# A change to a kernel

A Trainium2 kernel in Tile. Each change is traced through the code before it is run; then its result is given, and at the end why.

## The inputs

From the reference program:

~~~python
D_MODEL = 2048
BATCH = 1
SEQ = 256
DEPTH = 2
N_META = 16
N_MIXERS = 2
N_RWKV = (DEPTH + 1) // 2
N_GLA = DEPTH // 2
D_FF = 4 * D_MODEL
NORM_EPS = 1e-6
RW_HEAD = 64
RW_HEADS = D_MODEL // RW_HEAD
RW_DECAY_LORA = 96
RW_AAA_LORA = 96
RW_MV_LORA = 64
RW_GATE_LORA = 256
RW_GN_EPS = 64e-5
GLA_HEADS = 4
GLA_DK = D_MODEL // 2
GLA_DV = D_MODEL
GLA_HK = GLA_DK // GLA_HEADS
GLA_HV = GLA_DV // GLA_HEADS
GLA_GATE_LORA = 16
GLA_TAU = 16.0
GLA_CHUNK = 64
GLA_HEAD_EPS = 1e-5
GLA_IN = 2 * GLA_DK + 2 * GLA_DV + GLA_GATE_LORA
kernel_name = 'meta_rwkv7_gla_sqrelu_hybrid'
_drawn_inputs = setup_inputs
def setup_inputs(seed: int = 0) -> dict:
    key = jax.random.key(seed)
    ks = iter(jax.random.split(key, 48))
    f32 = jnp.float32
    D = D_MODEL
    def nrm(shape, scale):
        return jax.random.normal(next(ks), shape, f32) * scale
    def unif(shape, lo, hi):
        return jax.random.uniform(next(ks), shape, f32, lo, hi)
    return {
        'x': nrm((BATCH, SEQ, D), 1.0),
        'meta': nrm((N_META, D), 1.0),
        'norm_mix': 1.0 + nrm((DEPTH, D), 0.05),
        'norm_mlp': 1.0 + nrm((DEPTH, D), 0.05),
        'norm_f': 1.0 + nrm((D,), 0.05),
        'mlp_w1': nrm((DEPTH, D, D_FF), D ** -0.5),
        'mlp_w2': nrm((DEPTH, D_FF, D), D_FF ** -0.5),
        'rw_mix': unif((N_RWKV, 6, D), 0.0, 1.0),
        'rw_w_rkv': nrm((N_RWKV, 3, D, D), D ** -0.5),
        'rw_w0': unif((N_RWKV, D), -6.0, -0.5),
        'rw_w1': nrm((N_RWKV, D, RW_DECAY_LORA), D ** -0.5),
        'rw_w2': nrm((N_RWKV, RW_DECAY_LORA, D), 0.5 * RW_DECAY_LORA ** -0.5),
        'rw_a0': nrm((N_RWKV, D), 0.1),
        'rw_a1': nrm((N_RWKV, D, RW_AAA_LORA), D ** -0.5),
        'rw_a2': nrm((N_RWKV, RW_AAA_LORA, D), RW_AAA_LORA ** -0.5),
        'rw_v0': nrm((N_RWKV - 1, D), 0.1),
        'rw_v1': nrm((N_RWKV - 1, D, RW_MV_LORA), D ** -0.5),
        'rw_v2': nrm((N_RWKV - 1, RW_MV_LORA, D), RW_MV_LORA ** -0.5),
        'rw_g1': nrm((N_RWKV, D, RW_GATE_LORA), D ** -0.5),
        'rw_g2': nrm((N_RWKV, RW_GATE_LORA, D), RW_GATE_LORA ** -0.5),
        'rw_k_k': 0.85 + nrm((N_RWKV, D), 0.05),
        'rw_k_a': 1.0 + nrm((N_RWKV, D), 0.05),
        'rw_r_k': nrm((N_RWKV, RW_HEADS, RW_HEAD), 0.1),
        'rw_ln_w': 1.0 + nrm((N_RWKV, D), 0.05),
        'rw_ln_b': nrm((N_RWKV, D), 0.01),
        'rw_w_o': nrm((N_RWKV, D, D), D ** -0.5),
        'gla_w_in': nrm((N_GLA, D, GLA_IN), D ** -0.5),
        'gla_w_a2': nrm((N_GLA, GLA_GATE_LORA, GLA_DK), GLA_GATE_LORA ** -0.5),
        'gla_b_a': nrm((N_GLA, GLA_DK), 0.1),
        'gla_gn_w': 1.0 + nrm((N_GLA, GLA_DV), 0.05),
        'gla_w_o': nrm((N_GLA, GLA_DV, D), GLA_DV ** -0.5),
    }
def setup_inputs(seed=0):
    import zlib
    import numpy as np
    out = dict(_drawn_inputs(seed))
    spreads = {}
    factors = {'rw_w1': 3.741, 'rw_w2': 3.787, 'rw_ln_b': 8.0, 'gla_b_a': 3.003, 'gla_gn_w': 3.212}
    for name, (base, spread) in spreads.items():
        noise = np.random.default_rng([zlib.crc32(name.encode()), seed]).standard_normal(out[name].shape)
        drawn = base * np.exp(spread * noise) if base else spread * noise
        out[name] = __import__('jax').numpy.asarray(drawn.astype(out[name].dtype))
    for name, factor in factors.items():
        out[name] = (out[name] * factor).astype(out[name].dtype)
    return out
~~~

## The kernel

This version passes the check below. Parts that the changes do not touch are left out, as marked.

~~~python
from contextlib import ExitStack
import numpy as np
import concourse.bass as bass
import concourse.tile as tile
from concourse import mybir
from concourse._compat import with_exitstack
F32 = mybir.dt.float32
F32R = mybir.dt.float32r
AF = mybir.ActivationFunctionType
ALU = mybir.AluOpType
AX = mybir.AxisListType
PSUM = bass.MemoryType.PSUM
DRAM = bass.MemoryType.DRAM
P = 128
D = 2048
KT = D // P
NMETA = 16
SEQ = 256
T = NMETA + SEQ
TQ = 320
FF = 4 * D
NHB = FF // D
HEAD = 64
NG = 4
C = 64
NC4 = 4
DECAY = float(np.exp(-0.5))
NORM_EPS = 1e-6
GN_EPS = 64e-5
HK = 256
HV = 512
GH = 4
TAU = 16.0
HEAD_EPS = 1e-5
VEC = ["norm_mix0", "norm_mix1", "norm_mlp0", "norm_mlp1", "norm_f", "mix0", "mix1", "mix2", "mix3",
       "mix4", "mix5", "w0", "a0", "k_k", "k_a", "r_k", "ln_w", "ln_b", "gn_w"]
VI = {n: i for i, n in enumerate(VEC)}
class Kern:
    def __init__(self, ctx, tc, ap):
        self.ctx, self.tc, self.nc, self.ap = ctx, tc, tc.nc, ap
        self.cp = ctx.enter_context(tc.tile_pool(name="cp", bufs=1))
        self.wp = ctx.enter_context(tc.tile_pool(name="wp", bufs=1))
        self.ps = ctx.enter_context(tc.tile_pool(name="ps", bufs=1, space=PSUM))
        self.dp = ctx.enter_context(tc.tile_pool(name="dp", bufs=1, space=DRAM))
        self.uid = 0
        self.hp = ctx.enter_context(tc.tile_pool(name="hp", bufs=1))
        self.xp = ctx.enter_context(tc.tile_pool(name="xp", bufs=1))
        self.raw_bufs, self.hi_bufs = 3, 2
        self.split_parts = 1
    def nm(self, s):
        self.uid += 1
        return f"{s}_{self.uid}"
    def t(self, pool, shape, tag, bufs=1, dt=F32):
        return pool.tile(shape, dt, tag=tag, bufs=bufs, name=self.nm(tag))
    def xs(self, pool):
        if pool is not self.xp:
            return [self.t(pool, [P, 2, T], "x", KT, F32R) for _ in range(KT)]
        pairs = [self.t(pool, [P, 4, T], "x", KT // 2, F32R) for _ in range(KT // 2)]
        return [p[:, 2 * i : 2 * i + 2] for p in pairs for i in range(2)]
    def pt(self, tag, bufs):
        return self.ps.tile([P, 512], F32, tag=tag, bufs=bufs, name=self.nm(tag))
    def pj(self):
        return self.pt("pj", 2)
    def pm(self):
        return self.pt("pm", 1)
    def ptr(self):
        return self.pt("pt", 2)
    def pry(self):
        return self.pt("pry", 1)
    def pu(self):
        return self.pt("pu", 2)
    def vec(self, name, j):
        c = VI[name] * KT + j
        return self.vecs[:, c : c + 1]
    def consts(self):
# ... lines 76 to 87 left out
        self.b_a = self.vecs[:, len(VEC) * KT :]
        self.omka = self.t(self.cp, [P, KT], "omka")
        c = VI["k_a"] * KT
        nc.vector.tensor_scalar(out=self.omka, in0=self.vecs[:, c : c + KT], scalar1=-1.0, scalar2=1.0,
                                op0=ALU.mult, op1=ALU.add)
        self.tiny = self.t(self.cp, [P, 1], "tiny")
# ... lines 94 to 99 left out
    def wload(self, src, prio=2000):
        nc = self.nc
        with self.tc.high_priority(offset=prio) if prio else ExitStack():
            raw = self.t(self.wp, [P, 1024], "raw", self.raw_bufs)
            w = src.shape[-1]
            nc.sync.dma_start(raw[:, :w], src)
            hi = self.t(self.wp, [P, 1024], "hi", self.hi_bufs, F32R)
            lo = self.t(self.wp, [P, 1024], "lo", self.hi_bufs, F32R)
            n = w // self.split_parts
            for i in range(self.split_parts):
                h = slice(i * n, i * n + n)
                nc.scalar.copy(hi[:, h], raw[:, h])
                nc.vector.tensor_tensor(out=lo[:, h], in0=raw[:, h], in1=hi[:, h].bitcast(F32), op=ALU.subtract)
        return hi, lo
    def mm3(self, out, hi, lo, ws, xh, xl, first, last):
        nc = self.nc
        nc.tensor.matmul(out, hi[:, ws], xh, start=first, stop=False)
        nc.tensor.matmul(out, hi[:, ws], xl, start=False, stop=False)
        nc.tensor.matmul(out, lo[:, ws], xh, start=False, stop=last)
    def mms(self, hi, lo, ops, first, last):
        nc = self.nc
        for i, p in [(i, p) for i in range(len(ops)) for p in (0, 1)] + [(i, 2) for i in range(len(ops))]:
            out, ws, x = ops[i]
            nc.tensor.matmul(out, (hi, hi, lo)[p][:, ws], x[:, p % 2], start=first(i) and p == 0, stop=last(i) and p == 2)
            yield
    def proj(self, srcs, x, n, off=0, bank=None):
        ps = bank() if bank else self.pj()
        nk = 8 * len(srcs)
        for i, s in enumerate(srcs):
            hi, lo = self.wload(s)
            ops = [(ps[:, :n], slice(j * P, (j + 1) * P), x[8 * i + j][:, :, off : off + n]) for j in range(8)]
            for _ in self.mms(hi, lo, ops, lambda j: i + j == 0, lambda j: 8 * i + j == nk - 1):
                pass
        return ps[:, :n]
    def projw(self, srcs, x, off=0):
        nc = self.nc
        ps = self.pj()
        wide = ps.rearrange("p (a t) -> p a t", a=2)
        nk = 8 * len(srcs)
        for i, s in enumerate(srcs):
            hi, lo = self.wload(s)
            for j in range(8):
                kt = 8 * i + j
                ws = slice(j * P, (j + 1) * P)
                nc.tensor.matmul(wide, hi[:, ws], x[kt][:, :, off : off + SEQ], start=kt == 0, stop=False)
                nc.tensor.matmul(ps[:, :SEQ], lo[:, ws], x[kt][:, 0, off : off + SEQ], start=False, stop=kt == nk - 1)
        return ps[:, :SEQ], ps[:, SEQ:]
    def joined(self, pool, halves):
        nc = self.nc
        a, b = halves
        c = self.t(pool, [P, SEQ], "cj", 2)
        nc.scalar.copy(c, b)
        nc.vector.tensor_tensor(out=c, in0=a, in1=c, op=ALU.add)
        return c
    def addto(self, h, halves):
        for a in halves:
            self.nc.vector.tensor_tensor(out=h, in0=a, in1=h, op=ALU.add)
    def proj32(self, srcs, x, n):
        nc = self.nc
        ps = self.pj()
        for i, s in enumerate(srcs):
            with self.tc.high_priority(offset=2000):
                raw = self.t(self.wp, [P, 1024], "raw", self.raw_bufs)
                nc.sync.dma_start(raw, s)
            for j in range(8):
                kt = 8 * i + j
                nc.tensor.matmul(ps[:, :n], raw[:, j * P : (j + 1) * P], x(kt), start=kt == 0, stop=kt == 8 * len(srcs) - 1)
        return ps[:, :n]
    def rstd_from(self, pool, ss, n, scale, eps, tag, bufs=1):
        nc = self.nc
        r = self.t(pool, [P, n], tag, bufs)
        nc.scalar.activation(r, ss, AF.Ln, scale=scale, bias=self.eps[eps])
        nc.scalar.activation(r, r, AF.Exp, scale=-0.5)
        return r
    def prep(self, tmp, kt, h, gname, xt, acc, n):
        nc = self.nc
        g = self.vec(gname, kt)
        nc.scalar.mul(xt[:, 0, :n], h, g)
        nc.vector.scalar_tensor_tensor(out=xt[:, 1, :n], in0=h, scalar=g, in1=xt[:, 0, :n].bitcast(F32),
                                       op0=ALU.mult, op1=ALU.subtract)
        self.sqacc(tmp, kt, h, acc, n)
    def sqacc(self, tmp, kt, h, acc, n, bufs=1):
        nc = self.nc
        if kt == 0:
            nc.scalar.activation(acc[:, :n], h, AF.Square)
        else:
            sq = self.t(tmp, [P, T], "sq", bufs)
            nc.scalar.activation(sq[:, :n], h, AF.Square)
            nc.vector.tensor_tensor(out=acc[:, :n], in0=acc[:, :n], in1=sq[:, :n], op=ALU.add)
    def accstd(self, pool, acc, n, tag="acc", bufs=1):
        ss = self.pm()
        self.nc.tensor.matmul(ss[:, :n], self.ones, acc[:, :n], start=True, stop=True)
        return self.rstd_from(pool, ss[:, :n], n, 1.0 / D, NORM_EPS, tag, bufs)
    def mlp(self, layer, x, rstd, hres, off, done):
        nc, tc, ap = self.nc, self.tc, self.ap
        n = T - off
        w1, w2 = ap[f"mlp_w1_{layer}"], ap[f"mlp_w2_{layer}"]
        with ExitStack() as es:
            hp = es.enter_context(tc.tile_pool(name=f"hid{layer}", bufs=1, side="right", reuse_waits="tile"))
            def up(b):
                hid = []
                for f in range(KT):
                    src = [w1[b * KT + f, i] for i in range(2)]
                    ps = self.joined(hp, self.projw(src, x)) if n == SEQ else self.proj(src, x, n)
                    z = self.t(hp, [P, T], "z", 2)[:, :n]
                    nc.vector.scalar_tensor_tensor(out=z, in0=ps, scalar=0.0, in1=rstd, op0=ALU.max, op1=ALU.mult)
# ... lines 206 to 212 left out
            def down(b, hid):
                for f in range(KT):
                    src = [w2[f, 2 * b + i] for i in range(2)]
                    self.addto(hres[:, f, off:], self.projw(src, hid) if n == SEQ else [self.proj(src, hid, n)])
                    if b == NHB - 1:
                        done(f)
# ... lines 219 to 224 left out
    def rwkv(self, done):
        nc, tc, ap = self.nc, self.tc, self.ap
        tt = lambda o, a, b, op=ALU.mult: nc.vector.tensor_tensor(out=o, in0=a, in1=b, op=op)
        outer = ExitStack()
        rp = outer.enter_context(tc.tile_pool(name="rw", bufs=1, reuse_waits="tile"))
# ... lines 230 to 232 left out
        rr = [self.t(rp, [P, T], f"r{i}") for i in range(KT)]
        WC = self.t(rp, [P, KT, NC4], "WC")
        early = ExitStack()
        ep = early.enter_context(tc.tile_pool(name="early", bufs=1, side="right", reuse_waits="tile"))
        early2 = ExitStack()
        e2 = early2.enter_context(tc.tile_pool(name="early2", bufs=1, side="right", reuse_waits="tile"))
# ... lines 239 to 249 left out
        for kt in range(0, KT, 2):
# ... lines 251 to 254 left out
        ss = self.pm()[:, :T]
# ... lines 256 to 258 left out
        def mixed(o, kt, i):
            nc.vector.scalar_tensor_tensor(out=o, in0=d[:, kt], scalar=self.vec(f"mix{i}", kt), in1=hnp[:, kt, 1:],
                                           op0=ALU.mult, op1=ALU.add)
        def hl(mt, xm):
            nc.scalar.copy(mt[:, 0], xm)
            tt(mt[:, 1], xm, mt[:, 0].bitcast(F32), ALU.subtract)
        def mix1(i, mt, kt):
            xm = self.t(e2, [P, T], "xm", 2)
            mixed(xm, kt, i)
            hl(mt, xm)
        def mix(i, pool):
            out = [self.t(pool, [P, 2, T], "x", KT, F32R) for _ in range(KT)]
            for kt in range(KT):
                mix1(i, out[kt], kt)
            return out
        def mix32(i, pool):
            x = [self.t(pool, [P, 2, T], "x", KT) for _ in range(KT // 2)]
            for kt in range(KT):
                mixed(x[kt // 2][:, kt % 2], kt, i)
            return lambda kt: x[kt // 2][:, kt % 2]
        wr, wk, wv = (ap[f"w_rkv{i}"] for i in range(3))
        lw = ap["lora1"]
        pair = lambda w, f: [w[f, 0], w[f, 1]]
        NR = KT // 2
# ... lines 283 to 288 left out
        for kt in range(KT):
# ... lines 290 to 295 left out
            hl(xr[kt], xm)
            hi, lo = self.wload(ap["w_r0"][kt], 0)
            for _ in self.mms(hi, lo, [(pss[f], slice(f * P, f * P + P), xr[kt]) for f in range(NR)],
                              lambda f: kt == 0, lambda f: kt == KT - 1):
                pass
        for kt in range(KT):
            tt(d[:, kt], hnp[:, kt, :T], hnp[:, kt, 1:], ALU.subtract)
        for f in range(NR):
            nc.scalar.copy(rr[f], pss[f])
        xw = mix32(1, ep)
        xa = mix32(4, ep)
        tc.keep_in_program_order(nc.scalar.preload_act_table_set("sigmoid_and_others"))
        for f in (NR, NR + 1):
            nc.scalar.copy(rr[f], self.proj(pair(wr, f), xr, T))
        low = self.t(self.hp, [P, KT * T], "hres", 1, F32R)
        tw, ta = (low[:, i * 2 * T : (i + 1) * 2 * T].rearrange("p (h t) -> p h t", h=2) for i in range(2))
        for x, i, fn in ((tw, 0, AF.Tanh), (ta, 1, AF.Copy)):
            v = self.t(ep, [P, T], "kk", 2)
            nc.scalar.activation(v, self.proj32(pair(lw, i), (xw, xa)[i], T), fn)
            hl(x, v)
        l2 = {}
        def low_rank(f):
            raw = self.t(e2, [P, 2 * P], "l2", 3)
            nc.sync.dma_start(raw, ap["lora2"][f])
            o = 4 * T + f % 6 * 4 * P
            hi, lo = (low[:, o + 2 * P * i : o + 2 * P * i + 2 * P] for i in range(2))
            nc.scalar.copy(hi, raw)
            tt(lo, raw, hi.bitcast(F32), ALU.subtract)
            l2[f] = hi, lo
        def lora(f):
            hi, lo = l2[f]
            st = self.t(ep, [P, 2, T], ("ca", "bk")[f % 2], 2)
            zw, za = self.pm(), self.pry()
            for z, x, i in ((zw, tw, 0), (za, ta, 1)):
                self.mm3(z[:, :T], hi, lo, slice(i * P, i * P + P), x[:, 0], x[:, 1], True, True)
            sg = self.t(ep, [P, T], "iW", 2)
            nc.scalar.activation(sg, zw[:, :T], AF.Sigmoid, bias=self.vec("w0", f))
            nc.scalar.activation(st[:, 1], za[:, :T], AF.Sigmoid, bias=self.vec("a0", f))
            nc.vector.tensor_tensor_scan(out=st[:, 0], data0=m64, data1=sg, initial=0.0, op0=ALU.mult, op1=ALU.add)
            nc.sync.dma_start(cad[f], st.rearrange("p a t -> p (a t)"))
            if f + 4 < KT:
                low_rank(f + 4)
        for f in range(4):
            low_rank(f)
        xg = mix32(5, ep)
        for f in range(NR + 2, KT):
            nc.scalar.copy(rr[f], self.proj(pair(wr, f), xr, T))
            if f == NR + 2:
                for i in range(2):
                    nc.scalar.activation(gs[i], self.proj32(pair(lw, 2 + i), xg, T), AF.Sigmoid)
                xk = mix(2, ep)
            for i in range(3 if f < 14 else 2):
                lora(3 * (f - 10) + i if f < 14 else 12 + 2 * (f - 14) + i)
        hres = self.hres = self.t(self.hp, [P, KT, T], "hres")
        tc.keep_in_program_order(nc.scalar.preload_act_table_set("natural_log_exp_and_others"))
        five = lambda x: x[:, :TQ].rearrange("p (c t) -> p c t", c=5)
        bks, ars = ([self.t(ep, [P, 5, 2, C], n, 2) for _ in range(2)] for n in ("bk", "ar"))
        kks, iWs = ([self.t(ep, [P, TQ], n, 2) for _ in range(2)] for n in ("kk", "iW"))
        kxs = [self.t(ep, [P, 2, TQ], "kx", 2) for _ in range(2)]
        Wfs = [self.t(ep, [P, TQ + 1], "W", 2) for _ in range(2)]
        for i in range(2):
            nc.gpsimd.memset(ars[i][:, 4], 0.0)
            for x in (kks[i], iWs[i]):
                nc.gpsimd.memset(x[:, T:], 0.0)
            nc.gpsimd.memset(kxs[i][:, :, T:], 0.0)
            nc.gpsimd.memset(Wfs[i][:, T + 1 :], 0.0)
            nc.gpsimd.memset(Wfs[i][:, 0:1], 1.0)
        left = ExitStack()
        slot = lambda tag, n: self.t(self.wp if tag in ("hi", "lo", "raw") else self.xp if tag == "x" else lp, [P, n], tag,
                                     dict(ring=3, hi=2, lo=2, raw=self.raw_bufs, x=KT // 2)[tag])
        order = [(c, g) for g in range(4) for c in range(2)] + [(c, g) for c in (2, 3) for g in range(4)]
        order += [(4, g) for g in range(4)]
        loaded = []
        def uload(c, g):
            t = slot("ring", 1024).rearrange("p (a f n) -> p a f n", a=2, f=4)
            for i, d in enumerate((bkd, ard)):
                nc.sync.dma_start(t[:, i], d[c][:, 4 * g : 4 * g + 4])
            return t
        def more():
            if order:
                loaded.append((uload(*order[0]), *order.pop(0)))
        def bsum(f):
            rk = self.pu()[:, :T]
            nc.tensor.matmul(rk, self.bones, rr[f], start=True, stop=True)
            nc.scalar.copy(rr[f], rk)
        cas = {}
        def caload(f):
            cas[f] = self.t(ep, [P, 2, T], "ca", 2)
            nc.sync.dma_start(cas[f].rearrange("p a t -> p (a t)"), cad[f])
        caload(0)
        for f in range(KT):
            if f + 1 < KT:
                caload(f + 1)
            r = rr[f]
            bk, ar, kk, iW, kx, Wf = (b[f % 2] for b in (bks, ars, kks, iWs, kxs, Wfs))
            W = Wf[:, 1:]
            ps = self.proj(pair(wk, f), xk, T, bank=self.ptr if f % 2 else None)
            ca = cas.pop(f)
            sq = self.t(ep, [P, T], "sq", 2)
            nc.scalar.activation(W[:, :T], ca[:, 0], AF.Exp, scale=-DECAY)
            nc.scalar.activation(iW[:, :T], ca[:, 0], AF.Exp, scale=DECAY)
            nc.scalar.mul(kk[:, :T], ps, self.vec("k_k", f))
            nc.scalar.activation(sq, kk[:, :T], AF.Square)
            kn = kx[:, 0, :T]
            nc.scalar.activation(kn, ca[:, 1], AF.Identity, scale=self.vec("k_a", f), bias=self.omka[:, f : f + 1])
            if f:
                bsum(f - 1)
            ss = self.pm()[:, :T]
            nc.tensor.matmul(ss, self.bones, sq, start=True, stop=True)
            nc.scalar.activation(sq, ss, AF.Ln, bias=self.tiny)
            nc.scalar.activation(sq, sq, AF.Exp, scale=-0.5)
            tt(kn, ps, kn)
            nc.vector.scalar_tensor_tensor(out=kk[:, :T], in0=sq, scalar=1e12, in1=kk[:, :T], op0=ALU.min, op1=ALU.mult)
            tt(ar[:, :, 0], five(kk), five(Wf))
            nc.scalar.copy(ar[:, :, 0, 0], kk[:, ::C])
            tt(kx[:, 1, :T], kk[:, :T], ca[:, 1])
            tt(bk.rearrange("p c s t -> p s c t"), kx.rearrange("p s (c t) -> p s c t", c=5),
               five(iW).unsqueeze(1).to_broadcast([P, 2, 5, C]))
            nc.sync.dma_start(bkd[:, :, f].rearrange("c p n -> p c n"), bk.rearrange("p c s t -> p c (s t)"))
            tt(ar[:, :4, 1], r[:, : 4 * C].rearrange("p (c t) -> p c t", c=4), W[:, : 4 * C].rearrange("p (c t) -> p c t", c=4))
            tt(ar[:, 4, 1, : T - 4 * C], r[:, 4 * C :], W[:, 4 * C : T])
            nc.sync.dma_start(ard[:, :, f].rearrange("c p n -> p c n"), ar.rearrange("p c s t -> p c (s t)"))
            nc.vector.scalar_tensor_tensor(out=r, in0=r, scalar=self.vec("r_k", f), in1=kn, op0=ALU.mult, op1=ALU.mult)
            nc.scalar.copy(WC[:, f], W[:, C - 1 : 4 * C : C])
            if f == 3:
                xv = self.xs(self.xp)
                for kt in range(KT):
                    mix1(3, xv[kt], kt)
                early2.close()
                lp = left.enter_context(tc.tile_pool(name="rec0", bufs=1, reuse_waits="tile"))
                AMs = [self.t(lp, [P, 32, P], "AM0")]
                more()
                more()
            if f == 8:
                more()
        bsum(KT - 1)
        early.close()
        rec = ExitStack()
        kp = rec.enter_context(tc.tile_pool(name="rec", bufs=1, side="right", reuse_waits="tile"))
        AM2, AM1, AM3 = (self.t(kp, [P, 32, P], f"AM{c}") for c in (2, 1, 3))
        AMs += [AM1, AM2, AM3]
        AMr = self.t(kp, [64, 32, 64], "AMr")
        TA, X, T2 = (self.t(kp, [P, 32, 32], n) for n in ("TA", "X", "T2"))
        X4 = T2.rearrange("p a b -> p (a b)")[0:64, :512].rearrange("p (a b) -> p a b", a=16)
        sb = self.t(kp, [P, KT, HEAD], "S")
        amof = lambda c: AMs[c] if c < NC4 else AMr
        def scores(t, c, g, bank):
            n = C if c < NC4 else 32
            pv = [bank().rearrange("p (h m) -> p h m", h=4)[: 2 * n, :, : 2 * n] for _ in range(2)]
            for p in range(4):
                for q in range(2):
                    rows = slice(64 * q, 64 * q + 64)
                    ar = t[rows, 1, p].rearrange("p (s t) -> p s t", s=2)[:, :, :n]
                    for u in range(2):
                        nc.tensor.matmul(pv[q][n * u : n * u + n, p], t[rows, 0, p, C * u : C * u + n], ar,
                                         start=True, stop=True)
            pe(0.95)
            return lambda: mask(c, g, pv, n)
        def mask(c, g, pv, n):
            mk = self.maskA if c < NC4 else self.maskR
            for q in range(2):
                dve(0.73 if c < NC4 else 0.44)
                tt(amof(c)[:, 8 * g + q : 8 * g + 8 : 2], pv[q], mk.unsqueeze(1).to_broadcast([2 * n, 4, 2 * n]))
        upd = lambda n: self.t(kp, [P, 256], "upd", 1)[:, :n]
        cost = lambda n: 0.19 + 0.00103 * n
        clock = [0.0, 0.0]
        todo, slack = [], [1.0]
        def pe(us):
            clock[0] += us
            fill()
        def dve(us):
            clock[1] = max(clock) + us
        def fill(all=False):
            while todo:
                if todo[0][1] is None:
                    todo[0][1] = next(todo[0][0], "end")
                c = todo[0][1]
                if c == "end":
                    todo.pop(0)
                    continue
                if not all and clock[1] + c > clock[0] + slack[0]:
                    return
                clock[1] = max(clock[1], clock[0] - 2.0) + c
                todo[0][1] = None
        def eliminate(X, n, rows):
            k = rows.stop - rows.start
            x = X[rows]
            for s in range(1, n - 1):
                a, m = n - 1 - s, s
                yield cost(a * m)
                w = upd(a * m)[rows].rearrange("p (a b) -> p a b", a=a)
                tt(w, x[:, s + 1 : n, s : s + 1].to_broadcast([k, a, m]), x[:, s : s + 1, :m].to_broadcast([k, a, m]))
                yield cost(a * m)
                tt(x[:, s + 1 : n, :m], x[:, s + 1 : n, :m], w, ALU.add)
        def invert(i):
            bands = [(2 * i + a, b) for a in range(2) for b in range(2)]
            diag = lambda c, u: AMs[c][64 + 32 * u : 96 + 32 * u, :, 32 * u : 32 * u + 32]
            halves = (slice(0, 16), slice(16, 32))
            for b, (c, u) in enumerate(bands):
                nc.scalar.copy(TA[32 * b : 32 * b + 32], diag(c, u))
            for k in halves:
                yield 1.15
                nc.vector.transpose(X[:, k], TA.rearrange("p h t -> p t h")[:, k])
            nc.gpsimd.memset(X.rearrange("p a b -> p (a b)")[:, ::33], 1.0)
            yield from eliminate(X, 32, slice(0, P))
            for k in halves:
                yield 1.15
                nc.vector.transpose(T2.rearrange("p h s -> p s h")[:, k], X.rearrange("p t s -> p s t")[:, k])
            for k in halves:
                yield 1.15
                nc.vector.transpose(TA.rearrange("p h t -> p t h")[:, k], X[:, k])
            yield 1.3
            for b, (c, u) in enumerate(bands):
                (nc.scalar.copy if b < 2 else nc.vector.tensor_copy)(diag(c, u), TA[32 * b : 32 * b + 32])
            yield 0.65
            nc.vector.tensor_copy(X[64:96], T2[0:32])
        def invert_short():
            a = AMr[32:64, :, 0:16].rearrange("p h t -> p t h")
            yield 1.15
            nc.vector.transpose(X4[32:64], a)
            nc.gpsimd.memset(X4[32:64].rearrange("p a b -> p (a b)")[:, ::33], 1.0)
            yield from eliminate(X4, 16, slice(32, 64))
            yield 1.15
            nc.vector.transpose(a, X4[32:64])
        def merge(c, bank, second, ve=False):
            am, t11, qs, pq = AMs[c], (X, T2)[c % 2], (TA, X)[c % 2], bank()
            for h in range(32):
# ... lines 523 to 536 left out
        def geom(c):
            full = c < NC4
            n = C if full else 32
            lo, up = slice(0, n), slice(n, 2 * n)
            return full, n, C if full else T - NC4 * C, amof(c), lo, up, (up, lo)
        def bload(z, c):
            BKz[z] = slot("ring", 1024).rearrange("p (f n) -> p f n", f=8)
            nc.sync.dma_start(BKz[z], bkd[c][:, 8 * z : 8 * z + 8])
        def aload(z, c):
            ARz[z, c] = slot("x", 1024).rearrange("p (f n) -> p f n", f=8)
            nc.sync.dma_start(ARz[z, c], ard[c][:, 8 * z : 8 * z + 8])
# ... lines 548 to 564 left out
        def keys(z, c):
            bkts[z] = slot("lo", 1024).rearrange("p (f n) -> p f n", f=8)
            for j in range(2):
                pb = self.ptr()
                for p in range(4):
                    nc.tensor.transpose(pb[:, p * P : p * P + P], BKz[z][:, 4 * j + p], self.ident)
                nc.scalar.copy(bkts[z][:, 4 * j : 4 * j + 4], pb.rearrange("p (f n) -> p f n", f=4))
            pe(1.05)
        def sides(z, c):
            full, n, nr, am, lo, up, at = geom(c)
            ra, uv = ras[z, c], uvs[z, c]
            nc.scalar.mul(uv[up, 0::2], ra[at[0]], -1.0)
            dve(0.65)
            nc.vector.tensor_scalar(out=uv[up, 1::2], in0=ra[at[1]], scalar1=-1.0, scalar2=None, op0=ALU.mult)
        def inner1(z, c, i):
            full, n, nr, am, lo, up, at = geom(c)
            nc.tensor.matmul(ras[z, c][at[i % 2], i // 2], am[:n, 16 * z + i, :n], uvs[z, c][:n, i], start=i < 2,
                             stop=c == 0 and i > 13)
        def inner(z, c):
            ras[z, c] = half(self.pj())
            for i in range(16):
                inner1(z, c, i)
            pe(1.0)
# ... lines 588 to 591 left out
            def a_part(p, q):
                rows = slice(64 * q, 64 * q + 64)
                nc.tensor.matmul(ra[at[q], p], AR[rows, p, :n], sb[rows, 8 * z + p], start=False, stop=p == 7)
            def r_part(p, q):
                rows = slice(64 * q, 64 * q + 64)
                nc.tensor.matmul(ry[rows, p, :nr], sb[rows, 8 * z + p], AR[rows, p, C : C + nr], start=p == 0, stop=False)
# ... lines 598 to 629 left out
        def learn(z, c):
            uv, pS = uvs[z, c], half(self.pu())
            for i in range(16):
                k = slice(64 * (i % 2), 64 * (i % 2) + 64)
                nc.tensor.matmul(pS[k, i // 2], bkts[z][:, i // 2, k], uv[:, i], start=i < 2, stop=i > 13)
            s, w = sb[:, 8 * z : 8 * z + 8], WC[:, 8 * z : 8 * z + 8, c].unsqueeze(2).to_broadcast([P, 8, HEAD])
            pe(1.05)
            if c:
                dve(0.69)
                tt(s, pS, s, ALU.add)
            dve(0.69)
            tt(s, s if c else pS, w)
        def emit(z, c):
            full, n, nr, am, lo, up, at = geom(c)
            uv, ry = uvs[z, c], rys[z, c] if c else half((self.pry if z else self.pm)())
            for i in range(16):
                k = slice(64 * (i % 2), 64 * (i % 2) + 64)
                nc.tensor.matmul(ry[k, i // 2, :nr], uv[: 2 * n, i], am[: 2 * n, 16 * z + i, n : n + nr],
                                 start=c == 0 and i < 2, stop=i > 13)
            pe(1.05)
            nc.scalar.copy(hres[:, 8 * z : 8 * z + 8, c * C : c * C + nr], ry[:, :, :nr])
        gw = lambda f: AMs[0 if f < 15 else 1].rearrange("p a b -> p (a b)")[:, f % 15 * T : f % 15 * T + T]
        g2s = {}
        def gate(f, ve=False):
            if f % 4 == 0:
                g2s[f // 4] = slot("raw", 1024).rearrange("p (f i n) -> p f i n", f=4, i=2)
                nc.sync.dma_start(g2s[f // 4], ap["g2"][f : f + 4].rearrange("f p i n -> p f i n"))
            pg = self.ptr()[:, :T]
            for i in range(2):
                nc.tensor.matmul(pg, g2s[f // 4][:, f % 4, i], gs[i], start=i == 0, stop=i == 1)
            pe(1.0)
            if ve:
                dve(0.44)
                nc.vector.tensor_copy(gw(f), pg)
            else:
                nc.scalar.copy(gw(f), pg)
        def bonus(f):
            nc.vector.scalar_tensor_tensor(out=rr[f], in0=rr[f], scalar=self.vec("ln_b", f), in1=gw(f), op0=ALU.add,
                                           op1=ALU.mult)
        def bonuses():
            for f in range(10):
                yield 0.52
                bonus(f)
        yo = []
        ys = {}
        def variance(f):
            sq = ys[f] = (TA, X)[f % 6 // 3].rearrange("p a b -> p (a b)")[:, f % 3 * T : f % 3 * T + T]
            nc.scalar.activation(sq, hres[:, f], AF.Square)
            va = self.pm()[:, :T]
            nc.tensor.matmul(va, self.bones, sq, start=True, stop=True)
            nc.scalar.activation(sq, va, AF.Ln, scale=1.0 / HEAD, bias=self.eps[GN_EPS])
            nc.scalar.activation(sq, sq, AF.Exp, scale=-0.5)
        def scaled(f):
            sq = ys[f]
            nc.vector.scalar_tensor_tensor(out=sq, in0=hres[:, f], scalar=self.vec("ln_w", f), in1=sq, op0=ALU.mult,
                                           op1=ALU.mult)
            nc.sync.dma_start(hres[:, f], ap["hT"][:, f])
            tt(sq, sq, gw(f))
            tt(sq, sq, rr[f], ALU.add)
            nc.scalar.copy(yo[f][:, 0], sq)
        def low(f):
            tt(yo[f][:, 1], ys[f], yo[f][:, 0].bitcast(F32), ALU.subtract)
        srcs = [s for f in range(KT) for s in pair(wv, f)] + [ap["rw_oK"][k] for k in range(KT)]
        weights = []
        def ahead():
            if srcs:
                weights.append(self.wload(srcs.pop(0)))
        def v_proj(f):
            ps = self.pj()[:, :T]
            for i in range(2):
                hi, lo = weights.pop(0)
                ops = [(ps, slice(j * P, j * P + P), xv[8 * i + j]) for j in range(8)]
                for n, _ in enumerate(self.mms(hi, lo, ops, lambda j: i + j == 0, lambda j: 8 * i + j == KT - 1)):
                    if n == 2 and (f, i) != (KT - 1, 1):
                        ahead()
                    if n % 3 == 2:
                        yield
            nc.scalar.copy(hres[:, f], ps)
        def unit():
            m = scores(*loaded.pop(0), self.pu if len(order) % 2 else self.ptr)
            more()
            return m
        self.split_parts = 2
        ahead()
        with tc.manual_schedule(engines={mybir.EngineType.PE, mybir.EngineType.DVE}):
            later, step, mstep = [], 0, None
            at = [16 * f + s for f in range(KT) for s in ((4, 9, 14) if f < 2 else (4, 12) if f == 2 or 8 < f < 15 else ())]
            for f in range(KT):
                for _ in v_proj(f):
                    step += 1
                    pe(0.376)
                    if step % 8 == 2 and step < 16 * KT - 4:
                        dve(1.34)
                    for x in [x for x in later if x[0] <= step]:
                        later.remove(x)
                        x[1]()
                    if step in at:
                        later.append((step + 4, unit()))
                        if step == 44:
                            later.append((49, lambda: todo.append([invert(0), None])))
                    if step % 16 == 12:
                        later.append((16 * f + 21, lambda f=f: (dve(0.44), tt(rr[f], rr[f], hres[:, f]))))
                    if step > 50 and not todo and mstep is None:
                        mstep = step + 8
                    if mstep and step - mstep in (0, 1, 5, 6):
                        k = step - mstep
                        merge(k % 5, self.pry if k % 5 else self.pm, k > 4)
                    if mstep and step == max(mstep + 8, 245):
                        todo.append([invert(1), None])
                    if step == 249:
                        bload(0, 0)
                        centre(0, 0, ("x", "x"))
                    if step == 252:
                        keys(0, 0)
            for x in later:
                x[1]()
            if mstep is None or mstep + 6 >= 16 * KT:
                raise RuntimeError(f"{mstep}")
            slack[0] = 0.25
# ... lines 749 to 754 left out
            for c in range(5):
                if c:
# ... lines 757 to 759 left out
                    if c == 1:
                        centre(1, 2, ("x", "hi"))
                    if c == 2:
                        merge(3, self.ptr, False)
                    if c == 3:
                        centre(1, 4, ("x",))
# ... lines 766 to 785 left out
                if c == 0:
                    centre(0, 2, ("x", "hi"))
                if c == 1:
                    for f in range(5):
# ... lines 790 to 792 left out
                    fill(True)
                    merge(2, self.ptr, False, True)
                    gate(8, True)
                    gate(9)
                    merge(2, self.ptr, True, True)
                    todo.append([invert_short(), None])
                    todo.append([bonuses(), None])
                if c == 2:
                    merge(3, self.ptr, True)
                    centre(0, 4, ("x",))
                if c == 3:
# ... lines 804 to 817 left out
            low(0)
            gate(14)
            gate(15)
            ahead()
            scaled(1)
            NB = 7
            pss = [b()[:, :T] for b in (self.pj, self.pj, self.ptr, self.ptr, self.pu, self.pu, self.pry)]
            for kt in range(KT):
                if kt + 2 < KT:
                    if kt + 2 > 9:
                        bonus(kt + 2)
                    scaled(kt + 2)
                if kt + 1 < KT:
                    low(kt + 1)
                hi, lo = weights.pop(0)
                ops = [(pss[f], slice(f * P, f * P + P), yo[kt]) for f in range(NB)]
                for i, _ in enumerate(self.mms(hi, lo, ops, lambda f: kt == 0, lambda f: kt == KT - 1)):
                    if i == 8 and kt + 3 < KT:
                        variance(kt + 3)
                if kt < KT - 2:
                    ahead()
        rec.close()
        left.close()
        self.split_parts = 1
        for f in range(KT):
            ps = pss[f] if f < NB else self.proj(pair(ap["rw_o"], f), yo, T)
            tt(hres[:, f], ps, hres[:, f], ALU.add)
            done(f)
        outer.close()
    def gla(self, x, rstd, hres, done):
        nc, tc, ap = self.nc, self.tc, self.ap
        tt = lambda o, a, b, op=ALU.mult: nc.vector.tensor_tensor(out=o, in0=a, in1=b, op=op)
        es = ExitStack()
        gp = es.enter_context(tc.tile_pool(name="gla", bufs=1, side="right", reuse_waits="tile"))
        win = ap["gla_in"]
        pair = lambda f: [win[f, 0], win[f, 1]]
        gc = self.t(gp, [P, 832], "gc")
        nc.sync.dma_start(gc, ap["gcst"])
        mG = gc[:, 0:T]
        mk = [gc[:, 272:528], gc[:, 528:784], gc[:16, 784 : 784 + 48]]
        mk2 = self.t(gp, [16, 64], "mk2")
        nc.sync.dma_start(mk2, ap["gmask2"])
        wa2 = self.t(gp, [P, 1024], "wa2")
# ... lines 861 to 863 left out
        za = self.t(gp, [P, T], "za")
        tt(za, self.proj(pair(48), x, T), rstd)
        rs = rstd[:, NMETA:]
        oT = [self.t(self.x2p, [P, 2, T], "x", KT, F32R) for _ in range(KT)]
        ext = [128, 256, 256, 320]
        KX = [self.t(gp, [P, 2, ext[i]], f"KX{i}") for i in range(4)]
        for i in range(4):
            nc.gpsimd.memset(KX[i][:, :, NMETA + C * (i + 1) :], 0.0)
        VV = [[self.t(gp, [P, 3, HV], f"V{n}{i}", 1, F32R) for n in "hl"] for i in range(2)]
# ... lines 873 to 875 left out
        A = self.t(gp, [P, 3, 2, SEQ], "A", 1, F32R)
        nc.gpsimd.memset(A[:, 2].bitcast(F32), 0.0)
        def hl(h, l, src):
            nc.scalar.copy(h, src)
            tt(l, src, h.bitcast(F32), ALU.subtract)
        for hd in range(GH):
            Q = self.t(gp, [P, 2, SEQ], "Q", 2)
            pzs = []
            for dt in range(2):
                j = 2 * hd + dt
                pzs.append((self.pry if dt else self.pm)()[:, :T])
                nc.tensor.matmul(pzs[dt], wa2[:, j * P : (j + 1) * P], za, start=True, stop=True)
            for dt in range(2):
                j, pz = 2 * hd + dt, pzs[dt]
                bj = self.b_a[:, j : j + 1]
                ab = self.t(gp, [P, T], "ab", 2)
                nc.scalar.activation(ab, pz, AF.Abs, bias=bj)
                nc.scalar.activation(ab, ab, AF.Exp, scale=-1.0)
                nc.scalar.activation(ab, ab, AF.Ln, bias=1.0)
                mn = self.t(gp, [P, T], "mn", 2)
                nc.vector.tensor_scalar(out=mn, in0=pz, scalar1=bj, scalar2=0.0, op0=ALU.add, op1=ALU.min)
# ... lines 897 to 899 left out
                eb, enb = self.t(gp, [P, T], "eb", 2), self.t(gp, [P, T], "enb", 2)
                nc.scalar.activation(eb, cum, AF.Exp, scale=1.0 / TAU)
                nc.scalar.activation(enb, cum, AF.Exp, scale=-1.0 / TAU)
                dec = self.t(gp, [P, T], "dec", 2)
                tt(dec[:, :NMETA], cum[:, NMETA - 1 : NMETA].to_broadcast([P, NMETA]), cum[:, :NMETA], ALU.subtract)
                c4 = cum[:, NMETA:].rearrange("p (c t) -> p c t", c=4)
                tt(dec[:, NMETA:].rearrange("p (c t) -> p c t", c=4), c4[:, :, C - 1 : C].to_broadcast([P, 4, C]), c4,
                   ALU.subtract)
                nc.scalar.activation(dec, dec, AF.Exp, scale=1.0 / TAU)
                pq = self.joined(gp, self.projw(pair(j), x, NMETA))
                nc.vector.scalar_tensor_tensor(out=Q[:, dt], in0=pq, scalar=HK ** -0.5, in1=rs, op0=ALU.mult, op1=ALU.mult)
# ... lines 911 to 923 left out
            VH, VL = VV[hd % 2]
# ... lines 925 to 993 left out
def trunk(ctx, tc, ap):
    K = Kern(ctx, tc, ap)
    nc = tc.nc
    out = ap["out"]
    st = {}
    def operand(gname, off, pool):
        def f(kt):
            if kt == 0:
                p = pool()
                st["x"] = K.xs(p)
                st["acc"] = K.t(K.sp, [P, T], "acc")
            K.prep(K.sp, kt, K.hres[:, kt, off:], gname, st["x"][kt], st["acc"], T - off)
        return f
    def x2():
        K.x2p = K.sp = ctx.enter_context(tc.tile_pool(name="x2", bufs=1, side="right", reuse_waits="tile"))
        return K.x2p
# ... lines 1010 to 1015 left out
    def last(kt):
        if kt == 0:
            st["acc"] = K.t(K.sp, [P, T], "acc")
        h = K.hres[:, kt, NMETA:]
        K.sqacc(K.sp, kt, h, st["acc"], SEQ)
        nc.scalar.mul(h, h, K.vec("norm_f", kt))
# ... lines 1022 to 1027 left out
def _tiles(w):
    k, f = w.shape
    return np.ascontiguousarray(w.reshape(k // 1024, 8, P, f // P, P).transpose(3, 0, 2, 1, 4)).reshape(
        f // P, k // 1024, P, 1024)
def _pad(w, cols):
    out = np.zeros((w.shape[0], cols), w.dtype)
    out[:, : w.shape[1]] = w
    return out
def _cols(v):
    return v.reshape(-1, P).T
# ... lines 1038 to 1056 left out
def kernel(**inputs):
# ... lines 1058 to 1093 left out
    ap = {k: nc.dram_tensor(k + "_d", v.shape, _mybir.dt.from_np(v.dtype), kind="ExternalInput").ap()
          for k, v in arr.items()}
    ap["out"] = nc.dram_tensor("out_d", (P, KT, n), F32, kind="ExternalOutput").ap()
# ... lines 1097 to 1102 left out
~~~

## The check

Each version is built for the chip and then run in the instruction-level simulator with its race detector on. The run must end, and the outputs must be finite and agree with the reference within bounds. A version can fail by a data race, a semaphore race, a deadlock, NaN or inf, wrong values, a read of memory that it has not written, or a refusal by the build. The simulator fills memory that was never written with NaN and refuses most reads of bytes that still belong to an earlier tile. Tile gives a tile its slot at its first write; tiles of one tag take their slots in the order in which the code first writes them, while other ready work may be reordered; a deadlock over slots is found when the kernel is built.

## Change 1, to the kernel above

~~~diff
--- before.py
+++ after.py
@@ -123,14 +123,18 @@
             nc.tensor.matmul(out, (hi, hi, lo)[p][:, ws], x[:, p % 2], start=first(i) and p == 0, stop=last(i) and p == 2)
             yield
     def proj(self, srcs, x, n, off=0, bank=None):
+        out = {}
+        for _ in self.proj_steps(srcs, x, n, out, off, bank):
+            pass
+        return out["ps"]
+    def proj_steps(self, srcs, x, n, out, off=0, bank=None):
         ps = bank() if bank else self.pj()
+        out["ps"] = ps[:, :n]
         nk = 8 * len(srcs)
         for i, s in enumerate(srcs):
             hi, lo = self.wload(s)
             ops = [(ps[:, :n], slice(j * P, (j + 1) * P), x[8 * i + j][:, :, off : off + n]) for j in range(8)]
-            for _ in self.mms(hi, lo, ops, lambda j: i + j == 0, lambda j: 8 * i + j == nk - 1):
-                pass
-        return ps[:, :n]
+            yield from self.mms(hi, lo, ops, lambda j: i + j == 0, lambda j: 8 * i + j == nk - 1)
     def projw(self, srcs, x, off=0):
         nc = self.nc
         ps = self.pj()
@@ -363,7 +367,7 @@
         left = ExitStack()
         slot = lambda tag, n: self.t(self.wp if tag in ("hi", "lo", "raw") else self.xp if tag == "x" else lp, [P, n], tag,
                                      dict(ring=3, hi=2, lo=2, raw=self.raw_bufs, x=KT // 2)[tag])
-        order = [(c, g) for g in range(4) for c in range(2)] + [(c, g) for c in (2, 3) for g in range(4)]
+        order = [(0, 0), (0, 1), (0, 2), (1, 0), (1, 1), (1, 2), (0, 3), (1, 3)] + [(c, g) for c in (2, 3) for g in range(4)]
         order += [(4, g) for g in range(4)]
         loaded = []
         def uload(c, g):
@@ -382,29 +386,27 @@
         def caload(f):
             cas[f] = self.t(ep, [P, 2, T], "ca", 2)
             nc.sync.dma_start(cas[f].rearrange("p a t -> p (a t)"), cad[f])
-        caload(0)
-        for f in range(KT):
-            if f + 1 < KT:
-                caload(f + 1)
-            r = rr[f]
-            bk, ar, kk, iW, kx, Wf = (b[f % 2] for b in (bks, ars, kks, iWs, kxs, Wfs))
-            W = Wf[:, 1:]
-            ps = self.proj(pair(wk, f), xk, T, bank=self.ptr if f % 2 else None)
-            ca = cas.pop(f)
-            sq = self.t(ep, [P, T], "sq", 2)
-            nc.scalar.activation(W[:, :T], ca[:, 0], AF.Exp, scale=-DECAY)
+        part = {}
+        def ahead_of(f):
+            kx, Wf, iW, ca = kxs[f % 2], Wfs[f % 2], iWs[f % 2], cas[f]
+            nc.scalar.activation(Wf[:, 1 : T + 1], ca[:, 0], AF.Exp, scale=-DECAY)
             nc.scalar.activation(iW[:, :T], ca[:, 0], AF.Exp, scale=DECAY)
+            nc.scalar.activation(kx[:, 0, :T], ca[:, 1], AF.Identity, scale=self.vec("k_a", f), bias=self.omka[:, f : f + 1])
+        def front(f, ps):
+            kk, kn = kks[f % 2], kxs[f % 2][:, 0, :T]
+            sq = part[f] = self.t(ep, [P, T], "sq", 2)
+            nc.scalar.activation(sq, ps, AF.Square, scale=self.vec("k_k", f))
             nc.scalar.mul(kk[:, :T], ps, self.vec("k_k", f))
-            nc.scalar.activation(sq, kk[:, :T], AF.Square)
-            kn = kx[:, 0, :T]
-            nc.scalar.activation(kn, ca[:, 1], AF.Identity, scale=self.vec("k_a", f), bias=self.omka[:, f : f + 1])
-            if f:
-                bsum(f - 1)
-            ss = self.pm()[:, :T]
+            tt(kn, ps, kn)
+        def back_sum(f):
+            sq, ss = part[f], self.pm()[:, :T]
             nc.tensor.matmul(ss, self.bones, sq, start=True, stop=True)
             nc.scalar.activation(sq, ss, AF.Ln, bias=self.tiny)
             nc.scalar.activation(sq, sq, AF.Exp, scale=-0.5)
-            tt(kn, ps, kn)
+        def back(f):
+            r, sq, ca = rr[f], part.pop(f), cas.pop(f)
+            bk, ar, kk, iW, kx, Wf = (b[f % 2] for b in (bks, ars, kks, iWs, kxs, Wfs))
+            W, kn = Wf[:, 1:], kx[:, 0, :T]
             nc.vector.scalar_tensor_tensor(out=kk[:, :T], in0=sq, scalar=1e12, in1=kk[:, :T], op0=ALU.min, op1=ALU.mult)
             tt(ar[:, :, 0], five(kk), five(Wf))
             nc.scalar.copy(ar[:, :, 0, 0], kk[:, ::C])
@@ -417,27 +419,37 @@
             nc.sync.dma_start(ard[:, :, f].rearrange("c p n -> p c n"), ar.rearrange("p c s t -> p c (s t)"))
             nc.vector.scalar_tensor_tensor(out=r, in0=r, scalar=self.vec("r_k", f), in1=kn, op0=ALU.mult, op1=ALU.mult)
             nc.scalar.copy(WC[:, f], W[:, C - 1 : 4 * C : C])
-            if f == 3:
+        rest = ExitStack()
+        rest.enter_context(tc.manual_schedule(engines={mybir.EngineType.PE}))
+        caload(0)
+        ahead_of(0)
+        for f in range(KT):
+            if f + 1 < KT:
+                caload(f + 1)
+            for n, _ in enumerate(self.proj_steps(pair(wk, f), xk, T, part, bank=self.ptr if f % 2 else None)):
+                if n == 23 and f:
+                    back_sum(f - 1)
+                    back(f - 1)
+                    if f + 1 < KT:
+                        ahead_of(f + 1)
+            if f == 0:
+                ahead_of(1)
+            front(f, part["ps"])
+            if f > 1:
+                bsum(f - 2)
+            if f == 2:
                 xv = self.xs(self.xp)
-                for kt in range(KT):
+            if 1 < f < 13:
+                for kt in range(KT * (f - 2) // 11, KT * (f - 1) // 11):
                     mix1(3, xv[kt], kt)
+            if f == 12:
                 early2.close()
                 lp = left.enter_context(tc.tile_pool(name="rec0", bufs=1, reuse_waits="tile"))
                 AMs = [self.t(lp, [P, 32, P], "AM0")]
                 more()
                 more()
-            if f == 8:
                 more()
-        bsum(KT - 1)
-        early.close()
         rec = ExitStack()
-        kp = rec.enter_context(tc.tile_pool(name="rec", bufs=1, side="right", reuse_waits="tile"))
-        AM2, AM1, AM3 = (self.t(kp, [P, 32, P], f"AM{c}") for c in (2, 1, 3))
-        AMs += [AM1, AM2, AM3]
-        AMr = self.t(kp, [64, 32, 64], "AMr")
-        TA, X, T2 = (self.t(kp, [P, 32, 32], n) for n in ("TA", "X", "T2"))
-        X4 = T2.rearrange("p a b -> p (a b)")[0:64, :512].rearrange("p (a b) -> p a b", a=16)
-        sb = self.t(kp, [P, KT, HEAD], "S")
         amof = lambda c: AMs[c] if c < NC4 else AMr
         def scores(t, c, g, bank):
             n = C if c < NC4 else 32
@@ -711,7 +723,7 @@
             return m
         self.split_parts = 2
         ahead()
-        with tc.manual_schedule(engines={mybir.EngineType.PE, mybir.EngineType.DVE}):
+        with tc.manual_schedule(engines={mybir.EngineType.DVE}):
             later, step, mstep = [], 0, None
             at = [16 * f + s for f in range(KT) for s in ((4, 9, 14) if f < 2 else (4, 12) if f == 2 or 8 < f < 15 else ())]
             for f in range(KT):
@@ -723,6 +735,22 @@
                     for x in [x for x in later if x[0] <= step]:
                         later.remove(x)
                         x[1]()
+                    if step == 4:
+                        back_sum(KT - 1)
+                    if step == 8:
+                        bsum(KT - 2)
+                        dve(3.3)
+                        back(KT - 1)
+                    if step == 18:
+                        bsum(KT - 1)
+                        early.close()
+                        kp = rec.enter_context(tc.tile_pool(name="rec", bufs=1, side="right", reuse_waits="tile"))
+                        AM2, AM1, AM3 = (self.t(kp, [P, 32, P], f"AM{c}") for c in (2, 1, 3))
+                        AMs += [AM1, AM2, AM3]
+                        AMr = self.t(kp, [64, 32, 64], "AMr")
+                        TA, X, T2 = (self.t(kp, [P, 32, 32], n) for n in ("TA", "X", "T2"))
+                        X4 = T2.rearrange("p a b -> p (a b)")[0:64, :512].rearrange("p (a b) -> p a b", a=16)
+                        sb = self.t(kp, [P, KT, HEAD], "S")
                     if step in at:
                         later.append((step + 4, unit()))
                         if step == 44:
@@ -836,6 +864,7 @@
                         variance(kt + 3)
                 if kt < KT - 2:
                     ahead()
+        rest.close()
         rec.close()
         left.close()
         self.split_parts = 1
~~~

### Trace

1. Hunks in order.
 - `proj` becomes a wrapper over the generator `proj_steps`, which stores the bank view in `out["ps"]`.
 - `order` moves (0, 3) and (1, 3) to places seven and eight.
 - The key loop is split into `ahead_of`, `front`, `back_sum` and `back`. It touches `kks`, `kxs`, `Wfs`, `iWs`, `bks`, `ars`, tags `ca` and `sq`, and banks `pm`, `pu`, `pj` and `pt`.
 - The loop is pipelined under `manual_schedule` on PE. `mix1(3, ...)` is spread over f = 2..12, and `early2.close()`, `rec0` and three `more()` calls move to f = 12.
 - `early.close()` and the `kp` tiles move to step 18 of the v loop, with `back_sum(15)` at step 4, and `bsum(14)` and `back(15)` at step 8.
 - The inner `manual_schedule` drops PE.
 - `rest.close()` is added after that block.

2. `proj_steps`. Two sources give 2 × 24 = 48 yields, so n runs 0..47 and `n == 23` is the last yield of the first source. The lambdas read `i` while that `i` is current, so `start` is true only for kt 0 and `stop` only for kt 15. All three matmuls per kt are still issued. `wload` of the second source is now traced after `back(f-1)`, still at high priority. `part["ps"]` is set before the first yield and read by `front` after the last. The string key cannot collide with the integer keys. `proj` passes `off, bank` in their places.

3. Do the new pieces read anything before it is written?
 - f = 0: `caload(0)`, `ahead_of(0)`, `caload(1)`, the projection, `ahead_of(1)`, `front(0)`.
 - f = 1: `caload(2)`; at n = 23 `back_sum(0)`, `back(0)`, `ahead_of(2)`; then `front(1)`.
 - f = 7: `back(6)`, then `ahead_of(8)` writing parity 0, then `front(7)` and `bsum(5)`.
 - f = 15: `back(14)`, no `ahead_of`, `front(15)`, `bsum(13)`.

 `front(f)` multiplies `kn`, which `ahead_of(f)` wrote one trip earlier. `ahead_of(f+1)` overwrites parity (f+1)%2 only after `back(f-1)` has been traced, so Tile sees its reads first. The pads and the leading 1.0 come from the unchanged memsets. Every read has an earlier writer under the same name.

4. Values. `nc.scalar.activation(sq, ps, AF.Square, scale=self.vec("k_k", f))` gives (k_k·ps)², the former square of `kk`. The Trainium skill's ScalarE page states func(scale·in + bias), with scale allowed as a per-partition pointer, so the operand is legal. `tt(kn, ps, kn)` has one PSUM input.

5. Tag `ca` has two slots. At trip f, `caload(f+1)` is traced while ca(f-1) and ca(f) both still have readers to come. Is that a slot deadlock? The slot wanted is that of ca(f-1), whose last reader is `tt(kx[:, 1, :T], kk[:, :T], ca[:, 1])` in `back(f-1)`. That needs `back_sum(f-1)`, which needs `front(f-1)` and 24 matmuls of projection f. None of these reads ca(f+1), whose first reader is `ahead_of(f+1)`, after `back(f-1)`. Could the waiting load block the sync queue ahead of the weight loads that projection f needs? Tile gives the slot at the first write and lets other ready work go first, so the weight loads, with their own tags, pass it. There is no cycle; the load merely comes later.

6. Tag `sq`: `front(f)` is traced after `back(f-1)`, which reads the previous tile last, and the tag has two slots, so at most two are live. In `ep` no tag or shape grows.

7. PE order in the key loop. `back_sum(f-1)` sits after 24 matmuls of f, and its input comes from ScalarE on trip f-1's bank. `bsum(f-2)` needs `rr[f-2]` from `back(f-2)`, traced in trip f-1. `pm`, `pu` and the `pj`/`pt` alternation have no holder that waits on a later PE instruction. The eight banks remain 2+1+2+1+2.

8. `mix1` ranges: f = 2 gives range(0, 1), f = 7 gives range(7, 8), since 80//11 = 7 and 96//11 = 8, and f = 12 gives range(14, 16). Consecutive ends meet, so all sixteen are covered once. `xm` lives in `e2`, which closes after the last one. `rec0` still opens only after `early2` closes.

9. Do the uploads read DRAM that is not yet written? At f = 12, `back(11)` is traced, and the three loads are (0,0), (0,1), (0,2), rows f 0..11. The units run at steps 4, 9, 14, 20, 25 and so on. Their `more()` calls load (1,0), (1,1), (1,2), (0,3), (1,3). The first load touching f 12..15 is therefore at step 20, after `back(15)` at step 8 stored rows 15. The old order would have asked for (0,3) at step 14, which would also have been late enough. Tile's tracked write-then-read orders each load.

10. Names created at step 18. The masks run at steps 8, 13 and 18, the last in the `later` loop before the step-18 block; all are c = 0 and use `AMs[0]`. The fourth unit, (1,0), is issued at step 20 and masked at 24, when `AMs[1]` is AM1. `X`, `TA` and `T2` are first used by `invert(0)`, queued at step 49. The assignments stand in `rwkv` itself, so the nested functions see them. The eight units still cover c = 0, 1 by step 44, with the last mask at 48.

11. Banks in the v loop. `order` holds 17 after three pops, so the units alternate pu (step 4), pt (9), pu (14), pt (20). `bsum(14)` at step 8 wants a `pu` bank; the step-8 mask is traced just before it and releases both. `bsum(15)` at step 18 likewise follows that step's mask. DVE order at step 8 is mask, then `back(15)`. The mask waits for scores at PE step 4, and `back(15)` waits for `back_sum(15)` at PE step 4. PE then waits on DVE only for earlier DVE work. The `lo` subtraction for the third weight tile waits on PE work of steps 1..8, whose only DVE wait is the mask. No cycle appears.

12. `rr`: `bsum(14)` follows `back(14)`, and `bsum(15)` at 18 follows `back(15)` at 8. The first `tt(rr[f], rr[f], hres[:, f])` is at step 21 for f = 0, and those for f = 14 and 15 are far later.

13. Pools. `early.close()` follows the last `ep` use, `back(15)`. The `kp` tiles on the right side carry `reuse_waits="tile"`, so each waits only for the users of its own bytes: those that lie on the bytes of `bk` and `ar` wait for the DMAs out of them. The pools open together are as before, so no sum is needed.

14. The model clock: `dve(3.3)` at step 8 is overtaken by about 15 us of PE time before step 49, so `mstep` moves little and the `RuntimeError` guard is not approached.

15. Nesting the DVE schedule inside the PE one: the printed lines do not show how the builder combines them. With either reading Tile still sets the waits; a refusal of nesting cannot be read from these lines.

16. Weighing. The riskiest new access is the third live `ca` tile, closed by `ahead_of(f+1)` standing after `back(f-1)`. Next comes the step-20 load of (0,3), closed by `back(KT - 1)` at step 8. What remains is the builder's handling of nested schedules. The forecast is that the version passes.

Verdict before the run: it passes the check (chance of passing: 82 in 100).

### Result

The version passed the check. It also gave the right result on a Trainium2 chip.

## Why change 1 passed

A near version produced NaN or inf:

~~~text
NonfiniteError: bkd_4_78 has 16384 nan elements, 25%
~~~

From that version to this one:

~~~diff
--- before.py
+++ after.py
@@ -368,5 +368,5 @@
         slot = lambda tag, n: self.t(self.wp if tag in ("hi", "lo", "raw") else self.xp if tag == "x" else lp, [P, n], tag,
                                      dict(ring=3, hi=2, lo=2, raw=self.raw_bufs, x=KT // 2)[tag])
-        order = [(0, g) for g in range(4)] + [(1, g) for g in range(4)] + [(c, g) for c in (2, 3) for g in range(4)]
+        order = [(0, 0), (0, 1), (0, 2), (1, 0), (1, 1), (1, 2), (0, 3), (1, 3)] + [(c, g) for c in (2, 3) for g in range(4)]
         order += [(4, g) for g in range(4)]
         loaded = []
~~~

The easiest place to break is the upload that outruns its rows. `more()` reads four rows of `bkd` and `ard` per load, and row 15 is now stored only by `back(KT - 1)` at step 8 of the v loop.

Three loads stand at f = 12. The units at steps 4, 9, 14 and 20 then ask for places four to seven of `order`. Here these are (1, 0), (1, 1), (1, 2) and (0, 3), so the first load reaching row 15 is traced at step 20.

In the near version place four is (0, 3), so `unit()` at step 4 traces a read of rows 12 to 15 before the store. Tile can only order a read behind a write traced earlier. The message fits: 16384 = 128 × 128 elements, one row of the four in a 128 × 512 load, hence 25%. The message names only `bkd_4_78`, but rows 12 to 14 are stored inside the key loop, so by the code the row is 15.

The other side also holds. (1, 0) is scored at step 20 and masked at 24, after step 18 adds `AM1` to `AMs`. The rule comes from the code and the message. The kernel before the change stored every row before the v loop began.

The trace in hindsight. The forecast was right. Step 9 decided it, naming step 20 and `back(KT - 1)` at step 8.
Step 1, "moves (0, 3) and (1, 3) to places seven and eight": they stood there already; (0, 1), (0, 2), (1, 0) and (1, 1) moved.
Step 9, "The old order would have asked for (0,3) at step 14": place seven is asked for at step 20.
Step 11, "whose only DVE wait is the mask": the projection's matmuls there read `lo` and `xv`, which DVE writes, and do not wait for the mask; only `bsum(14)`, issued behind them, does.
Step 14, "about 15 us of PE time": 41 × 0.376 is 15.4, but seven `pe(0.95)` add 6.65, about 22.
Step 15 rested on unseen builder behaviour; the pass settles that the nested schedules build and run.

To carry over. When a producer's last step is moved into the consumer's loop, list which load each prefetch call asks for, in queue order, and check that the rows it reads are stored earlier in the code.
